# A change to a kernel

A Trainium2 kernel in raw Bass. Each change is traced through the code before it is run; then its result is given, and at the end why.

## The inputs

From the reference program:

~~~python
D_MODEL = 1024
BATCH = 1
SEQ = 512
DEPTH = 1
N_Q_HEADS = 16
N_KV_HEADS = 4
HEAD_DIM = 64
WINDOW = 128
ATTN_BLOCK = 128
ROPE_THETA = 500000.0
ROPE_DIM = HEAD_DIM // 4
HGRN_HEADS = 8
HGRN_DK = 128
HGRN_DV = 128
HGRN_CHUNK = 64
D_FF = 2816
ATTN_WIDTH = N_Q_HEADS * HEAD_DIM
KV_WIDTH = N_KV_HEADS * HEAD_DIM
HGRN_KWIDTH = HGRN_HEADS * HGRN_DK
HGRN_VWIDTH = HGRN_HEADS * HGRN_DV
IN_WIDTHS = (ATTN_WIDTH, KV_WIDTH, KV_WIDTH, HGRN_KWIDTH, HGRN_KWIDTH, HGRN_VWIDTH, HGRN_VWIDTH, D_MODEL, D_MODEL)
D_IN = sum(IN_WIDTHS)
DEEPNORM_ALPHA = (2 * DEPTH) ** 0.25
DEEPNORM_BETA = (8 * DEPTH) ** -0.25
LN_EPS = 1e-5
RMS_EPS = 1e-6
NEG_INF = -1e30
_first_inputs = first_inputs
_narrow_inputs = first_inputs
MIX_WIDTH = D_MODEL // 2
N_BRANCH = 4
EPS = 1e-6
RWKV_HEAD_DIM = 64
RWKV_HEADS = MIX_WIDTH // RWKV_HEAD_DIM
RWKV_DECAY_LORA = 64
RWKV_A_LORA = 64
RWKV_G_LORA = 128
RWKV_DECAY_SCALE = 0.6065306597
RWKV_GN_EPS = 64e-5
GLA_HEADS = 4
GLA_DV = MIX_WIDTH
def setup_inputs(seed=0):
    out = dict(first_inputs(seed))
    for name, value in second_inputs(seed + 1).items():
        if name != "x":
            out[name + "_2"] = value
    for name, value in third_inputs(seed + 2).items():
        if name != "x":
            out[name + "_3"] = value
    return out
def setup_inputs(seed=0):
    import zlib
    import numpy as np
    out = dict(_drawn_inputs(seed))
    spreads = {}
    factors = {'mlstm_i_bias_2': 200.0,
     'gm_ln_g_3': 25.336,
     'gm_ln_b_3': 27.659,
     'gm_b_s_3': 25.994,
     'fox_b_f_3': 46.544,
     'final_norm_g_3': 21.509,
     'ffn_norm_g_3': 3.215,
     'ffn_conv_b_3': 3.1,
     'fox_w_qkvf_3': 8.0,
     'fox_w_o_3': 8.0}
    for name, (base, spread) in spreads.items():
        noise = np.random.default_rng([zlib.crc32(name.encode()), seed]).standard_normal(out[name].shape)
        drawn = base * np.exp(spread * noise) if base else spread * noise
        out[name] = __import__('jax').numpy.asarray(drawn.astype(out[name].dtype))
    for name, factor in factors.items():
        out[name] = (out[name] * factor).astype(out[name].dtype)
    return out
~~~

## The kernel

This version passes the check below. Parts that the changes do not touch are left out, as marked.

~~~python
from contextlib import ExitStack
import math
import numpy as np
import concourse.bass as bass
from concourse import mybir
F32 = mybir.dt.float32
F32R = mybir.dt.float32r
ACT = mybir.ActivationFunctionType
ALU = mybir.AluOpType
AX_X = mybir.AxisListType.X
P = 128
S = 512
TT = S // P
D = 1024
DT = D // P
# ... lines 16 to 38 left out
    for base in (0, 64):
# ... lines 40 to 45 left out
        block = (s // (2 * half)) == (t // (2 * half))
# ... lines 47 to 53 left out
    for base in (0, 8, 64, 72):
# ... lines 55 to 81 left out
LINE = 128
def room(nc, stack, name, shape, dtype):
    t = stack.enter_context(nc.sbuf_tensor(name, shape, dtype))
    fill = -((4 * math.prod(shape[1:]) + 31) // 32 * 32) % LINE // 4
    if fill:
        stack.enter_context(nc.sbuf_tensor(f"{name}_fill", [P, fill], dtype))
    return t
class Stage:
# ... lines 90 to 98 left out
    def sb(self, name, shape, dtype=F32):
        return room(self.nc, self.stack, f"{self.name}_{name}", shape, dtype)
    def ps(self, name, shape):
        return self.stack.enter_context(self.nc.psum_tensor(f"{self.name}_{name}", shape, F32))
    def sem(self, name):
        self.sems.append(self.stack.enter_context(self.nc.semaphore(f"{self.name}_{name}")))
        return self.sems[-1]
class InOrder:
    def __init__(self, eng, sem):
        self.eng, self.sem, self.base, self.n = eng, sem, 0, 0
# ... lines 109 to 117 left out
        self.sem, self.names = sem, names.split()
        assert len(set(self.names)) == len(self.names)
    def wait(self, eng, name, r=0):
# ... lines 121 to 130 left out
        self.sem, self.even = sem, names.split()
# ... lines 132 to 135 left out
    def wait(self, eng, name, r=0):
# ... lines 137 to 145 left out
def tile_cols(k):
    return slice(k * P, (k + 1) * P)
class Ctx:
    def __init__(self, nc, table, column, ring):
        self.nc, self.table, self.column, self.ring = nc, table, column, ring
    def tab(self, name, part=P):
        at, width = TABLE_AT[name]
        return self.table[0:part, at:at + width]
    def col(self, name, i=0, n=1):
        at = COLUMN_AT[name] + i
# ... lines 156 to 158 left out
        self.hi, self.lo = of or (make(f"{name}_hi", shape, F32R), make(f"{name}_lo", shape, F32R))
        self.value = self.hi.bitcast(F32) if hasattr(self.hi, "bitcast") else self.hi[:].bitcast(F32)
# ... lines 161 to 163 left out
    def comes(self, sem, base, step=1):
# ... lines 165 to 171 left out
class Ring:
    RAW, SLOTS = 2, 3
    LOADED, READY = 4, 2
    def __init__(self, nc, stack):
        self.nc = nc
        self.raw = stack.enter_context(nc.sbuf_tensor("w_raw", [P, self.RAW, D], F32))
        self.hi = stack.enter_context(nc.sbuf_tensor("w_hi", [P, self.SLOTS, D], F32R))
        self.lo = stack.enter_context(nc.sbuf_tensor("w_lo", [P, self.SLOTS, D], F32R))
        self.hi_value = self.hi[:, :, :].bitcast(F32)
        self.landed = [stack.enter_context(nc.semaphore(f"w_landed{j}")) for j in range(self.RAW)]
        self.rounded, self.parted, self.used = (stack.enter_context(nc.semaphore(f"w_{n}")) for n in ("rounded", "parted", "used"))
        self.sources, self.taken, self.base, self.end = [], 0, 0, 0
    def add(self, source):
        s = self.taken
        if s < len(self.sources):
            assert repr(self.sources[s]) == repr(source), (s, self.sources[s], source)
        else:
            self.sources.append(source)
        self.taken += 1
        return s
    def follow(self, sources):
        assert self.taken == len(self.sources)
        self.base, self.end = self.end, self.taken
        self.sources.extend(sources)
        self.first_load, self.last_load = self.base + (self.LOADED if self.base else 0), self.end + len(sources)
        self.first_part, self.last_part = self.base + (self.READY if self.base else 0), self.end + (self.READY if sources else 0)
    def clear(self):
        for sem in (*self.landed, self.rounded, self.parted, self.used):
            self.nc.gpsimd.sem_clear(sem)
    def load(self, sp, s):
        if s < self.first_load or s >= self.last_load:
            return
        source = self.sources[s]
        if s >= self.RAW:
            sp.wait_ge(self.parted, s - self.RAW + 1)
        sp.dma_start(self.raw[:, s % self.RAW, 0:source.shape[-1]], source).then_inc(self.landed[s % self.RAW], 16)
# ... lines 208 to 220 left out
    def round(self, act, s):
        if self.mine(s):
            raw, hi, _, _ = self.views(s)
            self.wait_room(act, s)
            act.activation(hi, raw, ACT.Copy).then_inc(self.rounded, 1)
    def rest(self, eng, s):
        if self.mine(s):
            raw, _, lo, value = self.views(s)
# ... lines 229 to 239 left out
    def parts(self, pool):
        for s in range(self.first_part, self.last_part):
            raw, hi, _, _ = self.views(s)
            self.wait_room(pool, s)
            pool.tensor_copy(hi, raw).then_inc(self.rounded, 1)
            self.rest(pool, s)
    def products(self, pe, s, out, x, kt, ks, k0=0, start=True, stop=True, fresh=False):
        slot = s % self.SLOTS
# ... lines 248 to 257 left out
class Ahead:
    def __init__(self, st, c, x, w_d, n, inbox, banks, bias=None):
        self.c, self.x, self.n, self.ring = c, x, n, c.ring
        self.inbox, self.banks, self.bias = inbox, banks, bias or {}
        self.per = len(inbox)
        self.moved = st.sem("moved")
        self.pieces = {}
    def add(self, r, m, source):
        self.pieces[r, m] = self.ring.add(source)
# ... lines 267 to 284 left out
    def move(self, act, r, m):
        act.wait_ge(self.ring.used, self.pieces[r, m] + 1)
        bank = self.banks[m % len(self.banks)]
        if m in self.bias:
            act.activation(self.inbox[m], bank, ACT.Identity, bias=self.bias[m](r)).then_inc(self.moved, 1)
        else:
# ... lines 291 to 306 stand in the diff
        ident_r, masks_r = st.sb("ident_r", [P, P], F32R), st.sb("masks_r", [P, 2, P], F32R)
        top, nmax, rsum, esink, rinv = (st.sb(n, [P, units]) for n in ("top", "nmax", "rsum", "esink", "rinv"))
        sc, tr, o, pj = st.ps("sc", [P, 3, S]), st.ps("tr", [P, 2, S]), st.ps("o", [P, S]), st.ps("pj", [P, 2, S])
# ... lines 310 to 318 stand in the diff
        c.ring.follow(following)
        fetch = {3: 0, 6: 1, 7: 2} if group == 1 else {3: 0, 7: 1, 11: 2, 15: 3}
        halves = [slice(64 * h, 64 * h + 64) for h in range(2)]
        def unit(u):
            return u // 8, u % 8 // 2, u % 2
        with nc.Block() as block:
            @block.sync
            def _(sp):
                c.ring.load_from(sp, c.ring.base)
            @block.tensor
            def _(pe):
                pe.wait_ge(masked, 3)
                def body(p, first, last_round):
                    if rope:
                        ahead.landed(pe, p, group)
                        if not first:
# ... lines 335 to 346 stand in the diff
                    for t in range(TT):
                        last = pe.transpose(tr[:, 1, tile_cols(t)], box[:, group + 1, tile_cols(t)], c.tab("ident"))
                    last.then_inc(vturned, 1)
                    if not last_round:
                        for share in range(2):
# ... lines 352 to 359 stand in the diff
                            pe.wait_ge(exped, units * p + u - 2)
                        elif not first:
                            pe.wait_ge(exped, units * p)
                        k0, n = spans[i][0] * P, len(spans[i]) * P
                        pe.matmul(sc[:, u % 3, 0:n], qz[:, 2 * g + h, tile_cols(i)], kk[:, h % keys, k0:k0 + n], start=True, stop=False)
                        if rope and i:
                            pe.matmul(sc[:, u % 3, 0:P], ident_r[:, :], masks_r[:, 1, :], start=False, stop=False)
                        pe.matmul(sc[:, u % 3, n - P:n], ident_r[:, :], masks_r[:, 0, :], start=False,
                                  stop=True).then_inc(scored, 1)
                    for u in range(3):
                        scores(u)
                    pe.wait_ge(v_ready, 2 * (p + 1))
                    for u in range(units):
# ... lines 373 to 379 left out
                            last = pe.transpose(tr[:, u % 2, tile_cols(b)], prob[:, u % 2, tile_cols(b)], c.tab("ident"))
# ... lines 381 to 383 left out
                        if h:
                            pe.wait_ge(copied, units * p + u + 1)
                            if i == 0 and not (first and g == 0):
                                pe.wait_ge(stored, group * p + g)
                            n = len(spans[i])
                            for b2 in range(2):
                                for b in range(n):
                                    last = pe.matmul(o[:, tile_cols(i)], vz[:, b2, spans[i][b], :],
                                                     probT[:, (u - 1 + b2) % 4, tile_cols(b)],
                                                     start=b2 == 0 and b == 0, stop=b2 == 1 and b == n - 1)
                            last.then_inc(weighed, 1)
                each_round(pairs, body)
            @block.gpsimd
            def _(pool):
# ... lines 398 to 404 stand in the diff
                    if not first:
                        act.wait_ge(scored, units * p)
                        act.wait_ge(weighed, units // 2 * p)
                    if not rope:
                        ahead.landed(act, p)
                        for m in range(2 * group):
# ... lines 411 to 421 stand in the diff
                                       ACT.Copy).then_inc(v_ready, 1)
                    if sinks is not None:
                        q(act.activation(sink[:, :], sinks(2 * group * p, 2 * group), ACT.Copy))
                    def exps(u):
                        g, i, h = unit(u)
                        n = len(spans[i]) * P
                        act.wait_ge(maxed, units * p + u + 1)
                        if sinks is not None:
                            q(act.activation(esink[:, u:u + 1], sink[:, 2 * g + h:2 * g + h + 1], ACT.Exp, bias=nmax[:, u:u + 1]))
                        if not first or u >= 2:
                            act.wait_ge(transposed, units * p + u - 1)
                        act.activation(prob[:, u % 2, 0:n], sc[:, u % 3, 0:n], ACT.Exp, scale=scale,
                                       bias=nmax[:, u:u + 1], accum_out=rsum[:, u:u + 1]).then_inc(exped, 1)
                    def copies(u):
                        n = len(spans[unit(u)[1]]) * P
                        act.wait_ge(transposed, units * p + u + 1)
                        if not first or u >= 4:
                            act.wait_ge(weighed, units // 2 * p + u // 2 - 1)
                        act.activation(probT[:, u % 4, 0:n], tr[:, u % 2, 0:n], ACT.Copy).then_inc(copied, 1)
                    def store(g):
                        act.wait_ge(weighed, units // 2 * p + 4 * (g + 1))
                        if not first or g:
                            act.wait_ge(parted, group * p + g)
                        act.activation(out[:, :], o[:, :], ACT.Copy).then_inc(stored, 1)
# ... lines 446 to 461 left out
            def _(dve):
                dve.memset(qz[:, :, :], 0.0).then_inc(zeroed, 1)
                dve.memset(vz[:, :, :, :], 0.0).then_inc(zeroed, 1)
                dve.memset(kk[:, :, :], 0.0).then_inc(zeroed, 1)
                dve.tensor_copy(ident_r[:, :], c.tab("ident")).then_inc(masked, 1)
# ... lines 467 to 489 stand in the diff
                            dve.wait_ge(scored, units * p)
                        for m in range(group + 1):
                            dve.wait_ge(turned, (group + 1) * p + m + 1)
                            q(dve.tensor_tensor(rq[:, :], sc[:, 2 - m, :], c.tab("sin"), ALU.mult))
                            q(dve.tensor_tensor(box[:, m, :], box[:, m, :], c.tab("cos"), ALU.mult))
                            if m < group:
                                for half, n in zip(halves, (2 * m, 2 * m + 1)):
                                    last = dve.tensor_tensor(qz[half, n, :], box[half, m, :], rq[half, :], ALU.add)
                                    last.then_inc(q_ready, 1)
                                dve.wait_ge(q_ready, 2 * group * p + 2 * m + 2)
                            else:
                                dve.tensor_tensor(kk[:, 0, :], box[:, m, :], rq[:, :], ALU.add).then_inc(k_ready, 1)
                    def maxima(u):
# ... lines 503 to 508 left out
                        else:
                            q(dve.tensor_scalar(top[:, u:u + 1], top[:, u:u + 1], scale,
                                                sinks(2 * group * p + 2 * g + h), ALU.mult, ALU.max))
                            dve.tensor_scalar(nmax[:, u:u + 1], top[:, u:u + 1], -1.0, None, ALU.mult).then_inc(maxed, 1)
                    def normalise(u):
                        n = len(spans[unit(u)[1]]) * P
                        dve.wait_ge(exped, units * p + u + 1)
                        if sinks is not None:
                            q(dve.tensor_tensor(rsum[:, u:u + 1], rsum[:, u:u + 1], esink[:, u:u + 1], ALU.add))
                        q(dve.reciprocal(rinv[:, u:u + 1], rsum[:, u:u + 1]))
                        dve.tensor_scalar(prob[:, u % 2, 0:n], prob[:, u % 2, 0:n], rinv[:, u:u + 1], None,
                                          ALU.mult).then_inc(normed, 1)
# ... lines 521 to 528 stand in the diff
                            store(group * p + u // 8 - 1)
                        normalise(u)
                        if u + 2 < units:
                            maxima(u + 2)
# ... lines 533 to 538 stand in the diff
    q(act.activation(u, v, ACT.Abs))
    q(act.activation(u, u, ACT.Exp, scale=-1.0))
    return act.activation(u, u, ACT.Ln, bias=1.0)
def causal_conv(dve, q, out, pad, taps, weight, bias, done=None):
    q(dve.tensor_scalar(out, pad[:, 0:S], weight(0), bias, ALU.mult, ALU.add))
    for i in range(1, taps):
        last = dve.scalar_tensor_tensor(out, pad[:, i:i + S], weight(i), out, ALU.mult, ALU.add)
# ... lines 546 to 555 left out
    def wait(self, eng, name, r, i=None):
        i = self.per[name] - 1 if i is None else i
        eng.wait_ge(self.sems[name], r * self.per[name] + i + 1)
def rwkv(c, name, x, w_d, up_d, y, lora, keep, kept, spare, gate_d, part_out, pad, following):
    nc = c.nc
    with Stage(nc, name) as st:
# ... lines 562 to 572 left out
        landed, achain, chain, pre, stowed, zeroed = (st.sem(n) for n in ("landed", "achain", "chain", "pre", "stowed", "zeroed"))
# ... lines 574 to 580 left out
        ring, gate_left = c.ring, st.sem("gate_left")
        ahead = Ahead(st, c, x, w_d, 4, [pad[:, n, 1:] for n in range(3)], [b[7][:, :]])
        beside = {}
# ... lines 584 to 600 left out
            def _(sp):
                sp.dma_start(up[:, :, :, :], up_d.rearrange("r p n f -> p r n f")).then_inc(landed, 16)
                sp.dma_start(kept, keep).then_inc(stowed, 16)
                ring.load_from(sp, ring.base)
                sp.wait_ge(stowed, 16)
# ... lines 606 to 636 left out
                            last = pe.transpose(b[out][:, tile_cols(t)], src[:, tile_cols(t)], c.tab("ident"))
# ... lines 638 to 642 left out
                            last = pe.transpose(b[3 * h][:, tile_cols(t)], inv[:, h, t, :], c.tab("ident"))
# ... lines 644 to 852 left out
                        ev.done(dve.tensor_tensor(inv[:, h, :, :], wide("ident"), level[:, h, :, :], ALU.subtract), "inv0")
# ... lines 854 to 916 left out
                    ev.done(dve.tensor_tensor(y.lo[:, p, :], kn[:, :], y.value[:, p, :], ALU.subtract), "stored")
# ... lines 918 to 920 left out
    def __init__(self, c, st, on_pool=False):
        self.c, self.st, self.ring, self.on_pool = c, st, c.ring, on_pool
        self.acc, self.stat = st.ps("acc", [P, self.BANKS, S]), st.ps("stat", [P, 2, S])
        self.done = st.sem("done")
        self.achain, self.dchain = st.sem("achain"), st.sem("dchain")
# ... lines 926 to 941 left out
        self.first, self.n = flow.tiles, len(tiles)
        flow.tiles += len(tiles)
        self.pieces, self.banks, self.freed, self.ends = [], [], [], []
        for t, pieces in enumerate(tiles):
# ... lines 946 to 954 left out
    def sem(self, name):
        return self.flow.st.sem(f"{self.name}_{name}")
    def acc(self, t, bank=0):
        return self.flow.acc[:, self.banks[t][bank], :]
    def tensor(self, pe, after=None):
# ... lines 960 to 996 left out
    def __init__(self, flow, name, w_d, x, hidden, n, gate, together=1):
# ... lines 998 to 1011 left out
    def __init__(self, flow, name, w_d, x, hidden, n, rs, pad, gate, conv, gate_w, gate_b, val_w=None, val_b=None):
        super().__init__(flow, name, [[Piece(part, x, w_d[t, :, part, :], DT) for part in range(2)] for t in range(n)])
        self.hidden, self.rs, self.pad, self.gate, self.conv = hidden, rs, pad, gate, conv
# ... lines 1015 to 1076 left out
    def __init__(self, flow, name, w_d, src, kt, x, alpha, total, squares, sq, landed=None):
# ... lines 1078 to 1100 left out
    def __init__(self, flow, name, before, x, rs, small, g, b, pair=None, squares=None, sq=None):
        self.flow, self.name, self.before, self.x, self.pair, self.rs, self.small = flow, name, before, x, pair, rs, small
        self.g, self.b, self.squares, self.sq = g, b, squares, sq
        self.first = flow.tiles
# ... lines 1105 to 1107 left out
        self.stated, self.msq, self.varied, self.rooted, self.centred, self.scaled, self.normed, self.hid, self.squared, self.summed = (
            flow.st.sem(f"{name}_{n}") for n in
            ("stated", "msq", "varied", "rooted", "centred", "scaled", "normed", "hid", "squared", "summed"))
# ... lines 1111 to 1165 left out
    def __init__(self, flow, name, w_d, src, kt, x, squares, sq, g=None, pair=None, gf=None, squares_f=None, landed=None):
# ... lines 1167 to 1212 left out
    def __init__(self, flow, name, before, squares, rs, count, width=D):
        self.flow, self.before, self.squares, self.rs, self.count, self.width = flow, before, squares, rs, count, width
# ... lines 1215 to 1230 left out
        self.flow, self.before, self.r1, self.rs = flow, before, r1, rs
# ... lines 1232 to 1245 left out
        f, r1, rs = self.flow, self.r1, self.rs
# ... lines 1247 to 1257 left out
        self.flow, self.x, self.n, self.rs, self.g, self.pair, self.tmp = flow, x, n, rs, g, pair, tmp
        self.first = flow.tiles
# ... lines 1260 to 1279 left out
    def __init__(self, flow, name, w_d, x, n, out, rs=None, tmp=None, func=None, together=1):
        super().__init__(flow, name, [row_pieces(0, x, w_d[t], DT) for t in range(n)], together)
        self.rs, self.out, self.tmp, self.func, self.made = rs, out, tmp, func, self.sem("made")
# ... lines 1283 to 1310 left out
        self.hid, self.parted = flow.st.sem(f"{name}_hid"), flow.st.sem(f"{name}_parted")
# ... lines 1312 to 1318 left out
class Values:
    CHUNKS, PIECES = 4, 4
    def __init__(self, flow, name, w_d, x, rs, column, v, rows):
        self.flow, self.x, self.rs, self.column, self.v, self.rows = flow, x, rs, column, v, rows
        self.first, self.s0, self.banks, self.freed = flow.tiles, flow.ring.taken, [], []
# ... lines 1324 to 1333 left out
        self.made, self.gelued, self.turned, self.placed = (
            flow.st.sem(f"{name}_{n}") for n in ("made", "gelued", "turned", "placed"))
# ... lines 1336 to 1341 left out
            last = pe.transpose(f.stat[:, 1, tile_cols(t)], self.rs[:, tile_cols(t)], f.c.tab("ident"))
        last.then_inc(self.turned, 1)
    def place(self, dve):
        dve.wait_ge(self.turned, 1)
        first = self.flow.stat[:, 1, :].rearrange("p (t f) -> p t f", t=TT)[:, :, 0:1]
        dve.tensor_copy(self.column[:, :, :], first).then_inc(self.placed, 1)
    def tensor(self, pe, after=None):
        f, ring = self.flow, self.flow.ring
# ... lines 1350 to 1393 left out
        self.flow, self.v, self.rows, self.u, self.ws, self.bs = flow, v, rows, u, ws, bs
# ... lines 1395 to 1411 left out
    def load(self, sp, bs_d, ws_d, free):
        sp.wait_ge(self.flow.done, free)
        for h in range(2):
            sp.dma_start(self.bs[h], bs_d[:, 4 * h:4 * h + 4, :]).then_inc(self.landed, 16)
            sp.dma_start(self.ws[h], ws_d[:, 4 * h:4 * h + 4, :]).then_inc(self.landed, 16)
# ... lines 1417 to 1622 left out
    def sem(self, name):
        return self.side.st.sem(f"{self.name}_{name}")
# ... lines 1625 to 1702 left out
class Chunked(Branch):
# ... lines 1704 to 1720 left out
    TOGETHER = 1
    def rows(self, h):
        return slice(0, P) if self.TOGETHER == 1 else slice(64 * (h % 2), 64 * (h % 2) + 64)
# ... lines 1724 to 1859 left out
class Gla(Chunked):
    LOG, RATE, TOGETHER = ACT.Copy, 1.0 / 16, 2
# ... lines 1862 to 2059 left out
    def place(self, i):
        return (3 * (i % 2), 1, 2)
    def scores(self, b, j):
        at = S - P if j == 3 else 0
        return b[(1, 2, 3, 2)[j]][:, at:at + S - j * P]
# ... lines 2065 to 2131 left out
    def picks(self, dve, i):
        for h in range(2):
            pick_row(dve, self.c, self.pick[:, h, :], 2 * i + 8 + h).then_inc(self.picked, 1)
# ... lines 2135 to 2187 left out
        def place(name, make):
            with ExitStack() as s:
                return make(lambda n, shape: room(nc, s, f"{name}_{n}", shape, F32))
# ... lines 2191 to 2236 left out
            def _(sp):
                gla.sync(sp, a["gla_fup"])
                c.ring.load_from(sp, c.ring.base)
            @block.tensor
            def _(pe):
                lanes.tensor_move(pe, b)
                side.tensor(pe, first * DT)
                lanes.tensor_turn(pe, b)
                lanes.tensor_ends(pe, b)
                gla.tensor(pe, b)
                ml.tensor(pe, b)
                sd.tensor(pe, b)
            @block.gpsimd
            def _(pool):
                c.ring.parts(pool)
            @block.scalar
            def _(act):
                q = InOrder(act, achain)
                side.scalar(act, 1)
                lanes.scalar(act, q, b)
                side.scalar(act, first - 1)
                gla.scalar(act, q, b)
                ml.scalar(act, q, b, gla)
                sd.scalar(act, q, b, ml)
# ... lines 2261 to 2304 left out
            def _(sp):
                c.ring.load_from(sp, c.ring.base)
            @block.tensor
            def _(pe):
                side.tensor(pe, first * DT)
                hg.tensor(pe, b)
            @block.gpsimd
            def _(pool):
                c.ring.parts(pool)
            @block.scalar
            def _(act):
                q = InOrder(act, achain)
                hg.scalar_first(act)
                side.scalar(act, first)
                hg.scalar(act, q, b)
            @block.vector
            def _(dve):
                q = InOrder(dve, dchain)
                hg.vector_first(dve, q)
                hg.zero(dve)
                side.vector(dve, q, first)
                hg.vector(dve, q, b)
# ... lines 2327 to 2342 left out
            def _(sp):
                ring.load(sp, 0)
                ring.load(sp, 1)
                for n in range(4):
                    sp.dma_start(x[:, 2 * n:2 * n + 2, :], a["x"][:, 2 * n:2 * n + 2, :]).then_inc(x_landed[n], 16)
                for s in (2, 3):
                    ring.load(sp, s)
                sp.dma_start(c.table[:, :], a["table"]).then_inc(landed, 16)
                sp.dma_start(c.column[:, :], a["column"]).then_inc(landed, 16)
                ring.load_from(sp, 4)
            @block.tensor
            def _(pe):
                up.tensor(pe)
                down.tensor(pe)
                pe.wait_ge(landed, 32)
                ln.tensor(pe)
                first.tensor(pe)
# ... lines 2360 to 2406 left out
            def _(sp):
                c.ring.load_from(sp, c.ring.base)
            @block.tensor
            def _(pe):
                mg.tensor(pe)
                wo.tensor(pe)
                ln2.tensor(pe)
                up.tensor(pe)
                down.tensor(pe)
                ln3.tensor(pe)
                root.tensor(pe)
                narrow.tensor(pe)
                first.tensor(pe)
# ... lines 2420 to 2495 left out
            def _(sp):
                for k in range(DT):
                    sp.dma_start(x[:, k, :], kept[:, k, :]).then_inc(x_back[k], 16)
                    ring.load(sp, ring.base + k)
                for s in range(ring.base + DT, gmv.s0):
                    ring.load(sp, s)
                gms.load(sp, a["gm_bs"], a["gm_ws"], down.first)
                ring.load_from(sp, gmv.s0)
# ... lines 2504 to 2545 left out
            def _(pool):
                ring.rests(pool)
# ... lines 2548 to 2578 left out
def last_ffn(c, a, x, xn, y, hidden, w, rs, out_d):
    nc = c.nc
    with Stage(nc, "s4") as st:
        f = Flow(c, st)
        finished, stored = st.sem("finished"), st.sem("stored")
# ... lines 2584 to 2593 left out
            def _(sp):
                c.ring.load_from(sp, c.ring.base)
                for k in range(DT):
                    sp.wait_ge(finished, k + 1)
                    sp.dma_start(out_d[:, k, :], x[:, k, :]).then_inc(stored, 16)
                sp.wait_ge(stored, 16 * DT)
            @block.tensor
            def _(pe):
                wo.tensor(pe)
                up.tensor(pe, {0: root.tensor})
                down.tensor(pe)
                root_f.tensor(pe)
            @block.scalar
            def _(act):
                q = InOrder(act, f.achain)
                c.ring.round_first(act)
                wo.scalar(act)
                root.scalar(act, q)
                up.scalar(act)
                down.scalar(act)
                root_f.scalar(act, q)
# ... lines 2615 to 2627 left out
def build(nc, a, out_d):
    with ExitStack() as keep:
        def sb(name, shape, stack=keep):
            return room(nc, stack, name, shape, F32)
        def pair(name, tiles_, stack):
            return Pair(lambda n, shape, dtype: stack.enter_context(nc.sbuf_tensor(n, shape, dtype)), name, [P, tiles_, S])
        keep.enter_context(nc.sbuf_tensor("first_fill", [P, 8], F32))
# ... lines 2635 to 2640 left out
        with ExitStack() as blocks:
            xn, rs = pair("xn", DT, blocks), sb("rs", [P, S], blocks)
            with ExitStack() as s:
                sb("y_held", [P, 2 * DT * S], s)
                box_a = sb("box_a", [P, 4, S], s)
# ... lines 2646 to 2652 left out
            with ExitStack() as s:
# ... lines 2654 to 2658 left out
                attention(c, "att", xn, a["att_w"], y_a, [[0], [0, 1], [1, 2], [2, 3]], 2,
                          qb=lambda p: c.col("att_qb", p), kb=lambda r: c.col("att_kb", r), vb=lambda r: c.col("att_vb", r),
                          sinks=lambda h, n=1: c.col("sinks", h, n), rope=True, box=box_a,
                          following=[a["hg_w"][0, :, m, :] for m in range(4)])
# ... lines 2663 to 2670 left out
            with ExitStack() as s:
                half = lambda n: s.enter_context(nc.sbuf_tensor(n, [P, FT, S], F32R))
# ... lines 2673 to 2705 left out
                hidden0 = pair("hidden40", 2 * DT, s)
            with ExitStack() as s:
                sb("held3", [P, 2 * FT * S], s)
                w = Scratch(lambda n, shape: sb(f"{n}3", shape, s))
                mixer_end(c, a, x, xn, y_0, y_s, part, gates, merged, hidden, w, m, mixed, hidden0, rs, kept, box_a,
# ... lines 2711 to 2718 stand in the diff
                last_ffn(c, a, x, xn, y, hidden, w, rs, out_d)
        ring.clear()
def lay_out(i):
    i = {k: np.asarray(v) for k, v in i.items()}
# ... lines 2723 to 2760 left out
    r2, k2, v2, wlo, alo, glo, gq, gk, gv, gf, go, mqk, mv, mi, mf, mo, sz, sx, sb_, sc, sdt, fg = np.split(w, np.cumsum(
# ... lines 2762 to 2850 left out
~~~

## The check

Each version is built for the chip and then run in the instruction-level simulator with its race detector on. The run must end, and the outputs must be finite and agree with the reference within bounds. A version can fail by a data race, a semaphore race, a deadlock, NaN or inf, wrong values, a read of memory that it has not written, or a refusal by the build. The simulator fills memory that was never written with NaN and refuses most reads of bytes that still belong to an earlier tile.

## Change 1, to the kernel above

~~~diff
--- before.py
+++ after.py
@@ -291,16 +291,16 @@
             act.activation(self.inbox[m], bank, ACT.Copy).then_inc(self.moved, 1)
     def landed(self, eng, r, m=None):
         self.wait_moved(eng, r * self.per if m is None else (r - 1) * self.per + m + 1)
-def attention(c, name, x, w_d, y, spans, group, qb=None, kb=None, vb=None, sinks=None, forget=None, rope=False, box=None, following=()):
+def attention(c, name, x, w_d, y, spans, group, qb=None, kb=None, vb=None, sinks=None, rope=False, box=None, following=()):
     nc = c.nc
     scale = 0.125
     pairs, units = DT // group, 8 * group
-    keys = 1 if forget is None else 2
+    keys = 1
     with Stage(nc, name) as st:
         st.sb("box_held", [P, group + 2, S])
         qz, vz = st.sb("qz", [P, 2 * group, S]), st.sb("vz", [P, 2, TT, P])
         kk = st.sb("kk", [P, keys, S])
-        rq, pick = st.sb("rq", [P, S]), st.sb("pick", [P, 2, P])
+        rq = st.sb("rq", [P, S])
         out = st.sb("out", [P, S])
         prob, probT = st.sb("prob", [P, 2, S]), st.sb("probT", [P, 4, S])
         sink = st.sb("sink", [P, 2 * group])
@@ -310,9 +310,9 @@
         masked = st.sem("masked")
         vturned, zeroed, parted, outed, turned, q_ready, k_ready, v_ready = (
             st.sem(n) for n in ("vturned", "zeroed", "parted", "outed", "turned", "q_ready", "k_ready", "v_ready"))
-        scored, maxed, exped, normed, transposed, copied, weighed, stored, chain, achain, rows_made, rows_here, picked = (
+        scored, maxed, exped, normed, transposed, copied, weighed, stored, chain, achain = (
             st.sem(n) for n in ("scored", "maxed", "exped", "normed", "transposed", "copied", "weighed", "stored",
-                                "chain", "achain", "rows_made", "rows_here", "picked"))
+                                "chain", "achain"))
         bias = {m: (lambda r, m=m: qb(r * group + m)) for m in range(group)} | {group: kb, group + 1: vb} if qb else {}
         ahead = Ahead(st, c, x, w_d, pairs, [box[:, m, :] for m in range(group + 2)], [pj[:, m, :] for m in range(2)], bias)
         ahead.add_all(w_d)
@@ -335,12 +335,6 @@
                             pe.wait_ge(exped, units * p)
                         for m in range(group + 1):
                             pe.matmul(sc[:, 2 - m, :], c.tab("rot"), box[:, m, :], start=True, stop=True).then_inc(turned, 1)
-                    if forget is not None:
-                        pe.wait_ge(picked, 2 * (p + 1))
-                        if not first:
-                            pe.wait_ge(exped, units * p)
-                        for h in range(2):
-                            pe.matmul(sc[:, 1 + h, :], pick[:, h, :], forget[:, :], start=True, stop=True).then_inc(rows_made, 1)
                     ahead.landed(pe, p)
                     if not first:
                         pe.wait_ge(copied, units * p)
@@ -352,8 +346,6 @@
                             ahead.tensor_share(pe, p + 1, share, units)
                     pe.wait_ge(q_ready, 2 * group * (p + 1))
                     pe.wait_ge(k_ready, keys * (p + 1))
-                    if forget is not None:
-                        pe.wait_ge(rows_here, 2 * (p + 1))
                     def scores(u):
                         g, i, h = unit(u)
                         if u >= 3:
@@ -398,7 +390,7 @@
                 c.ring.parts(pool)
             @block.scalar
             def _(act):
-                act.wait_ge(zeroed, 3 if forget is None else 5)
+                act.wait_ge(zeroed, 3)
                 act.preload_act_table_set("exp_and_others")
                 q = InOrder(act, achain)
                 def body(p, first, last_round):
@@ -411,11 +403,6 @@
                             act.activation(qz[halves[m % 2], m, :], box[halves[m % 2], m // 2, :], ACT.Copy).then_inc(q_ready, 1)
                         for h in range(keys):
                             act.activation(kk[halves[h], h, :], box[halves[h], group, :], ACT.Copy).then_inc(k_ready, 1)
-                    if forget is not None:
-                        for h in range(2):
-                            row = slice(64 - 64 * h, 65 - 64 * h)
-                            act.wait_ge(rows_made, 2 * p + h + 1)
-                            act.activation(kk[row, h, :], sc[row, 1 + h, :], ACT.Copy).then_inc(rows_here, 1)
                     act.wait_ge(vturned, p + 1)
                     for h in range(2):
                         act.activation(vz[:, h, :, halves[h]], tr[:, 1, :].rearrange("p (t f) -> p t f", t=TT)[:, :, halves[h]],
@@ -467,23 +454,12 @@
                 for n, mask in enumerate(("mask_diag", "mask_prev")):
                     dve.tensor_copy(masks_r[:, n, :], c.tab(mask)).then_inc(masked, 1)
                 dve.wait_ge(zeroed, 3)
-                if forget is not None:
-                    for h in range(2):
-                        dve.memset(qz[64 - 64 * h:65 - 64 * h, h, :], 1.0).then_inc(zeroed, 1)
-                    dve.wait_ge(zeroed, 5)
                 q = InOrder(dve, chain)
                 def store(pair):
                     dve.wait_ge(stored, pair + 1)
                     dve.tensor_copy(y.hi[:, pair, :], out[:, :]).then_inc(outed, 1)
                     dve.wait_ge(outed, pair + 1)
                     dve.tensor_tensor(y.lo[:, pair, :], out[:, :], y.value[:, pair, :], ALU.subtract).then_inc(parted, 1)
-                def picks(p, first=False):
-                    if not first:
-                        dve.wait_ge(rows_made, 2 * p)
-                    for h in range(2):
-                        pick_row(dve, c, pick[:, h, :], 2 * p + h).then_inc(picked, 1)
-                if forget is not None:
-                    picks(0, True)
                 def body(p, first, last_round):
                     if rope:
                         if not first:
@@ -521,8 +497,6 @@
                     maxima(0)
                     maxima(1)
                     for u in range(units):
-                        if u == 4 and forget is not None and not last_round:
-                            picks(p + 1)
                         if u == 1 and not first:
                             store(group * p - 1)
                         if u % 8 == 2 and u > 8:
@@ -533,6 +507,244 @@
                     if last_round:
                         store(group * p + group - 1)
                 each_round(pairs, body)
+def forgetting(c, name, x, w_d, y, forget, box, following):
+    nc = c.nc
+    scale, pairs, units = 0.125, DT, 8
+    with Stage(nc, name) as st:
+        st.sb("box_held", [P, 3, S])
+        qz, kk, vz = st.sb("qz", [P, 2, 2, S]), st.sb("kk", [P, 2, 2, S]), st.sb("vz", [P, 2, 2, TT, P])
+        out, prob, probT = st.sb("out", [P, S]), st.sb("prob", [P, 2, S]), st.sb("probT", [P, 4, S])
+        ident_r, mask_r = st.sb("ident_r", [P, P], F32R), st.sb("mask_r", [P, P], F32R)
+        top, nmax, rsum, rinv = (st.sb(n, [P, pairs * units]) for n in ("top", "nmax", "rsum", "rinv"))
+        sc, tr, o, pj = st.ps("sc", [P, 3, S]), st.ps("tr", [P, 2, S]), st.ps("o", [P, S]), st.ps("pj", [P, 2, S])
+        rows_here = [st.sem(f"rows_here{q}") for q in range(2)]
+        cleared, one, masked, q_ready, k_ready, v_moved, vturned, v_ready = (
+            st.sem(n) for n in ("cleared", "one", "masked", "q_ready", "k_ready", "v_moved", "vturned", "v_ready"))
+        scored, topped, maxed, exped, inverted, normed, transposed, copied, weighed, stored, outed, parted = (
+            st.sem(n) for n in ("scored", "topped", "maxed", "exped", "inverted", "normed", "transposed", "copied", "weighed",
+                                "stored", "outed", "parted"))
+        pieces = {(p, m): c.ring.add(w_d[p, :, m, :]) for p in range(1, pairs) for m in range(3)}
+        c.ring.follow(following)
+        last = pairs * units
+        halves = [slice(64 * h, 64 * h + 64) for h in range(2)]
+        ones = [slice(64 - 64 * h, 65 - 64 * h) for h in range(2)]
+        def blocks(U):
+            return U % units // 2 + 1
+        def pieces_of(p):
+            return [(p, m, k) for m in range(3) for k in range(DT)]
+        def beside(p, u):
+            if p + 1 == pairs:
+                return []
+            return pieces_of(p + 1)[4 * u:4 * u + 4] if u < 4 else pieces_of(p + 1)[8 + 2 * u:10 + 2 * u]
+        def slot(p, n):
+            return (9 * p + n) % 2
+        def wait_slot(eng, p, n):
+            if n == 1:
+                p_, n_ = p - 1, units
+            elif n == 0:
+                p_, n_ = p - 1, units - 1
+            else:
+                p_, n_ = p, n - 2
+            if p_ >= 0:
+                if n_ == 0:
+                    eng.wait_ge(v_ready, 2 * (p_ + 1))
+                else:
+                    eng.wait_ge(copied, units * p_ + n_)
+        with nc.Block() as block:
+            @block.sync
+            def _(sp):
+                def rows(p):
+                    if p < 2:
+                        sp.wait_ge(cleared, 6 * p + 4)
+                    else:
+                        sp.wait_ge(scored, units * (p - 1))
+                    for h in range(2):
+                        sp.dma_start(kk[ones[h], p % 2, h, :], forget[2 * p + h:2 * p + h + 1, :]).then_inc(rows_here[p % 2], 16)
+                rows(0)
+                for s in range(c.ring.base, c.ring.last_load):
+                    at = s - c.ring.base
+                    if at % 3 == 0 and 3 <= at < 3 * pairs:
+                        rows(at // 3)
+                    c.ring.load(sp, s)
+            @block.tensor
+            def _(pe):
+                def fill(p, u):
+                    for q, m, k in beside(p, u):
+                        if k == 0:
+                            if m == 0:
+                                pe.wait_ge(k_ready, 2 * q)
+                            elif m == 1 and q > 1:
+                                pe.wait_ge(v_moved, q - 1)
+                            elif m == 2:
+                                pe.wait_ge(q_ready, 2 * q + 2)
+                        c.ring.products(pe, pieces[q, m], pj[:, (3 * q + m) % 2, :], x, DT, [k])
+                def turn_values(p):
+                    if p:
+                        pe.wait_ge(v_moved, p)
+                    wait_slot(pe, p, 0)
+                    for t in range(TT):
+                        done = pe.transpose(tr[:, slot(p, 0), tile_cols(t)], box[:, 2, tile_cols(t)], c.tab("ident"))
+                    done.then_inc(vturned, 1)
+                def scores(U):
+                    p, h = U // units, U % 2
+                    n, i = blocks(U) * P, blocks(U) - 1
+                    if U % units == 0:
+                        pe.wait_ge(rows_here[p % 2], 32 * (p // 2 + 1))
+                        pe.wait_ge(q_ready, 2 * (p + 1))
+                        pe.wait_ge(k_ready, 2 * (p + 1))
+                    if U >= 3:
+                        pe.wait_ge(exped, U - 2)
+                    pe.matmul(sc[:, U % 3, 0:n], qz[:, p % 2, h, tile_cols(i)], kk[:, p % 2, h, 0:n], start=True, stop=False)
+                    pe.matmul(sc[:, U % 3, n - P:n], ident_r[:, :], mask_r[:, :], start=False, stop=True).then_inc(scored, 1)
+                def weigh(U):
+                    p, i = U // units, blocks(U) - 1
+                    pe.wait_ge(copied, U + 1)
+                    pe.wait_ge(v_ready, 2 * (p + 1))
+                    if i == 0 and p:
+                        pe.wait_ge(stored, p)
+                    for h in range(2):
+                        for b in range(i + 1):
+                            done = pe.matmul(o[:, tile_cols(i)], vz[:, p % 2, h, b, :], probT[:, (U - 1 + h) % 4, tile_cols(b)],
+                                             start=h == 0 and b == 0, stop=h == 1 and b == i)
+                    done.then_inc(weighed, 1)
+                fill(0, 0)
+                turn_values(0)
+                pe.wait_ge(masked, 2)
+                for U in range(3):
+                    scores(U)
+                for U in range(last):
+                    p, u = U // units, U % units
+                    if U:
+                        fill(p, u)
+                    if U and u == 0:
+                        turn_values(p)
+                    pe.wait_ge(normed, U + 1)
+                    wait_slot(pe, p, u + 1)
+                    for b in range(blocks(U)):
+                        done = pe.transpose(tr[:, slot(p, u + 1), tile_cols(b)], prob[:, U % 2, tile_cols(b)], c.tab("ident"))
+                    done.then_inc(transposed, 1)
+                    if U + 3 < last:
+                        scores(U + 3)
+                    if U and U % 2 == 0:
+                        weigh(U - 1)
+                weigh(last - 1)
+            @block.gpsimd
+            def _(pool):
+                for q in range(2):
+                    for h in range(2):
+                        pool.memset(kk[halves[1 - h], q, h, :], 0.0).then_inc(cleared, 1)
+                        pool.memset(qz[halves[1 - h], q, h, :], 0.0).then_inc(cleared, 1)
+                    pool.wait_ge(cleared, 6 * q + 4)
+                    for h in range(2):
+                        pool.memset(vz[:, q, h, :, halves[1 - h]], 0.0).then_inc(cleared, 1)
+                    pool.wait_ge(cleared, 6 * q + 6)
+                c.ring.parts(pool)
+            @block.scalar
+            def _(act):
+                act.preload_act_table_set("exp_and_others")
+                def queries(p):
+                    act.wait_ge(c.ring.used, pieces[p, 0] + 1)
+                    if p >= 2:
+                        act.wait_ge(scored, units * (p - 1))
+                    for h in range(2):
+                        act.activation(qz[halves[h], p % 2, h, :], pj[halves[h], 3 * p % 2, :], ACT.Copy).then_inc(q_ready, 1)
+                def keys(p):
+                    act.wait_ge(c.ring.used, pieces[p, 1] + 1)
+                    if p >= 2:
+                        act.wait_ge(scored, units * (p - 1))
+                    for h in range(2):
+                        act.activation(kk[halves[h], p % 2, h, :], pj[halves[h], (3 * p + 1) % 2, :], ACT.Copy).then_inc(k_ready, 1)
+                def values(p):
+                    act.wait_ge(c.ring.used, pieces[p, 2] + 1)
+                    act.wait_ge(vturned, p)
+                    act.activation(box[:, 2, :], pj[:, (3 * p + 2) % 2, :], ACT.Copy).then_inc(v_moved, 1)
+                def place(p):
+                    act.wait_ge(vturned, p + 1)
+                    if p >= 2:
+                        act.wait_ge(weighed, units // 2 * (p - 1))
+                    turned = tr[:, slot(p, 0), :].rearrange("p (t f) -> p t f", t=TT)
+                    for h in range(2):
+                        act.activation(vz[:, p % 2, h, :, halves[h]], turned[:, :, halves[h]], ACT.Copy).then_inc(v_ready, 1)
+                def exps(U):
+                    n = blocks(U) * P
+                    act.wait_ge(maxed, U + 1)
+                    if U >= 2:
+                        act.wait_ge(transposed, U - 1)
+                    act.activation(prob[:, U % 2, 0:n], sc[:, U % 3, 0:n], ACT.Exp, scale=scale, bias=nmax[:, U:U + 1],
+                                   accum_out=rsum[:, U:U + 1]).then_inc(exped, 1)
+                def norms(U):
+                    n = blocks(U) * P
+                    act.wait_ge(inverted, U + 1)
+                    act.activation(prob[:, U % 2, 0:n], prob[:, U % 2, 0:n], ACT.Copy, scale=rinv[:, U:U + 1]).then_inc(normed, 1)
+                def copies(U):
+                    n = blocks(U) * P
+                    act.wait_ge(transposed, U + 1)
+                    if U >= 4:
+                        act.wait_ge(weighed, U // 2 - 1)
+                    act.activation(probT[:, U % 4, 0:n], tr[:, slot(U // units, U % units + 1), 0:n], ACT.Copy).then_inc(copied, 1)
+                def store(p):
+                    act.wait_ge(weighed, units // 2 * (p + 1))
+                    if p:
+                        act.wait_ge(parted, p)
+                    act.activation(out[:, :], o[:, :], ACT.Copy).then_inc(stored, 1)
+                for h in range(2):
+                    act.activation(qz[halves[h], 0, h, :], box[halves[h], 0, :], ACT.Copy).then_inc(q_ready, 1)
+                place(0)
+                exps(0)
+                exps(1)
+                norms(0)
+                for U in range(last):
+                    p, u = U // units, U % units
+                    if U and u == 0:
+                        place(p)
+                    if u == 1 and p:
+                        store(p - 1)
+                    copies(U)
+                    if U + 1 < last:
+                        norms(U + 1)
+                    if U + 2 < last:
+                        exps(U + 2)
+                    if p + 1 < pairs:
+                        if u == 1:
+                            queries(p + 1)
+                        if u == 3:
+                            keys(p + 1)
+                        if u == 7:
+                            values(p + 1)
+                store(pairs - 1)
+            @block.vector
+            def _(dve):
+                for h in range(2):
+                    dve.tensor_copy(kk[halves[h], 0, h, :], box[halves[h], 1, :]).then_inc(k_ready, 1)
+                dve.tensor_copy(ident_r[:, :], c.tab("ident")).then_inc(masked, 1)
+                dve.tensor_copy(mask_r[:, :], c.tab("mask_diag")).then_inc(masked, 1)
+                for q in range(2):
+                    dve.wait_ge(cleared, 6 * q + 4)
+                    for h in range(2):
+                        dve.memset(qz[ones[h], q, h, :], 1.0).then_inc(one, 1)
+                def split(p):
+                    dve.wait_ge(stored, p + 1)
+                    dve.tensor_copy(y.hi[:, p, :], out[:, :]).then_inc(outed, 1)
+                    dve.wait_ge(outed, p + 1)
+                    dve.tensor_tensor(y.lo[:, p, :], out[:, :], y.value[:, p, :], ALU.subtract).then_inc(parted, 1)
+                def maxima(U):
+                    n = blocks(U) * P
+                    dve.wait_ge(scored, U + 1)
+                    dve.tensor_reduce(top[:, U:U + 1], sc[:, U % 3, 0:n], AX_X, ALU.max).then_inc(topped, 1)
+                    dve.wait_ge(topped, U + 1)
+                    dve.tensor_scalar(nmax[:, U:U + 1], top[:, U:U + 1], -scale, None, ALU.mult).then_inc(maxed, 1)
+                def invert(U):
+                    dve.wait_ge(exped, U + 1)
+                    dve.reciprocal(rinv[:, U:U + 1], rsum[:, U:U + 1]).then_inc(inverted, 1)
+                maxima(0)
+                maxima(1)
+                for U in range(last):
+                    if U % units == 2 and U > units:
+                        split(U // units - 1)
+                    invert(U)
+                    if U + 2 < last:
+                        maxima(U + 2)
+                split(pairs - 1)
 def pick_row(dve, c, out, row):
     return dve.tensor_scalar(out, c.tab("ones"), c.table[:, bass.ds(row + TABLE_AT["ident"][0], 1)], None, ALU.mult)
 def log_sigmoid_act(act, q, u, v):
@@ -2711,8 +2923,7 @@
                           [a["fox_w"][1, :, m, :] for m in range(3)] + [a["fox_w"][2, :, 0, :]])
             with ExitStack() as s:
                 y = pair("y_fox", DT, s)
-                attention(c, "fox", xn, a["fox_w"], y, [list(range(i + 1)) for i in range(TT)], 1, forget=rs, box=box_a,
-                          following=[a["fox_o"][t] for t in range(4)])
+                forgetting(c, "fox", xn, a["fox_w"], y, rs, box_a, [a["fox_o"][t] for t in range(4)])
             with ExitStack() as s:
                 hidden = pair("hidden41", 2 * DT, s)
                 w = Scratch(lambda n, shape: sb(f"{n}4", shape, s))
~~~

### Trace

1. Hunks in order.
 - `attention` loses `forget`: `keys = 1`, and `pick`, `rows_made`, `rows_here` and `picked` go.
 - PE loses the row-broadcast matmuls into `sc[:, 1 + h, :]` and the `rows_here` wait.
 - ACT's initial wait becomes `zeroed, 3`; its row copies go.
 - DVE loses the two memsets of 1.0, the wait for 5, and `picks`.
 - New `forgetting`: two-deep `qz`, `kk`, `vz`; PSUM `sc` 3, `tr` 2, `o` 1, `pj` 2; semaphores including `cleared`, `one`, `rows_here[2]`; all five queues rewritten.
 - The fox call now goes to `forgetting`.

2. Removal in `attention`. Does a remaining wait lose its increments? The three zeroing memsets give `zeroed` 3, and both ACT and DVE wait for 3. The other users of `rows_made`, `rows_here` and `picked` went with them. The remaining printed call has `rope=True` and no `forget`. This closes.

3. Ring. `pieces` adds fox_w[1] m 0..2, then fox_w[2] m 0, matching the four sources announced by the preceding stage. There are 21 pieces plus four following, so `at` runs 0..24. `rows(at // 3)` fires at 3, 6, ..., 21, giving p 1..7, and `rows(0)` is separate. All eight pairs are covered.

4. PSUM has 3+2+1+2 = 8 banks, all of them. SBUF growth is about 9.5 KiB, but the total cannot be formed because constants and outer buffers are left out.

5. `pj` reuse. Piece index 3q+m alternates banks; its earlier occupant is index 3q+m-2. For m=0 that is keys of q-1, waited by `k_ready, 2 * q`. For m=1 it is values of q-1, waited by `v_moved, q - 1`. For m=2 it is queries of q, waited by `2 * q + 2`. `beside` gives k-steps 0..15 over u 0..3 and 16..23 over u 4..7, so queries at u=1, keys at u=3 and values at u=7 follow their last products. Bank reuse closes.

6. `k_ready` has two incrementers: DVE for pair 0, ACT later. Can ACT satisfy the early wait for 2? `keys(1)` waits on `used` for piece (1,1), whose products PE issues after `fill(0, 0)` has waited for `k_ready` 2. DVE's increments therefore come first. Closed.

7. `tr` reuse. Slot (9p+n)%2 was last used two positions earlier. For p=1,n=0 that is position 7 of pair 0, unit 6, and `copied` 7 is required. For n=1 it is unit 7, `copied` 8. For n=2 it is the value turn, `v_ready` 2(p+1). Each wait matches. `box[:, 2, :]` is overwritten by `values(p)` only after `vturned, p`, and is turned again after `v_moved, p`. Closed.

8. `sc`, `prob`, `probT`, `o`. `scores(3)` waits `exped` 1, and `exps(0)` itself follows `maxed` 1, so both readers of bank 0 have finished. `exps(2)` waits `transposed` 1. `copies(4)` waits `weighed` 1, and `weigh(1)` read units 0 and 1. `weigh(9)` waits `stored` 1 before reusing `o`. `store(1)` waits `parted` 1. At the end, `store(7)` waits `weighed` 32 and `split(7)` waits `stored` 8. All hold.

9. Deadlock? At U=8, PE needs `v_moved` 1, made by ACT at the end of iteration 7 after PE's `fill(0, 7)`. `scores(8)` is issued in iteration 5, while `keys(1)` ended ACT's iteration 3. DVE's `split(0)` at U=10 waits for ACT's `store(0)` in iteration 9, whose inputs are `maxima(10)` from DVE iteration 8 and `invert(9)`. No cycle appears.

10. Forget rows. `kk[ones[h], p % 2, h, :]` is partition 64 for h=0 and 0 for h=1, inside the half zeroed by Pool. `rows(0)` waits `cleared` 4 and `rows(1)` waits 10. Later, `rows(p)` waits `scored` 8(p-1), covering the last read of pair p-2. Two DMAs give 32 per pair on its parity's semaphore, and PE waits 32, 32, 64, 64, up to 128. The Trainium skill's DMA page says that only the full increment shows that the data landed; here the wait takes the full sum of both. Closed.

11. Zeroing of `vz`. PE has no direct wait on `cleared`. Is `weigh(1)` ordered after the memsets for q=0? DVE waits `cleared` 10 before `maxima(0)`; Pool passed `cleared` 6 before issuing the q=1 memsets. The chain maxed, exped, normed, transposed, copied leads to `weigh(1)`. That orders q=0. For q=1, the `cleared` wait for 12 precedes `c.ring.parts(pool)`. Whether `products` waits for those parts is in omitted lines; nothing here needs to rest on it.

12. The one row in `qz`. Who orders `dve.memset(qz[ones[h], q, h, :], 1.0).then_inc(one, 1)` before PE reads it? `scores(0)` reads `qz[:, 0, 0, 0:128]` over all 128 partitions, including row 64. `scores(1)` reads `qz[:, 0, 1, ...]`, including row 0. Before these, in the printed lines, PE has waited for:
 - `k_ready` 2, from DVE copies issued before the memsets.
 - `masked` 2, also incremented before the memsets.
 - `rows_here[0]` 32, from sync DMAs after Pool's `cleared` 4.
 - `q_ready` 2, from ACT copies.
 None follows the DVE memset. The semaphore `one` is named at creation and at its increment, and no queue in the wholly printed `forgetting` waits for it.

13. Could another chain carry it? DVE's first increment after those memsets is `topped` in `maxima(0)`, itself waiting for `scored` 1, which is after `scores(0)`. So no DVE progress can reach the first score. After `cleared` 4, DVE's memset and the sync DMA start independently; the DMA is likely slower, which would give right values, but this is timing, not order. `scores(2)` is likewise issued before any wait on `exped`. From `scores(3)` on, `exped` 1 depends on `maxed` 1, after all the memsets in DVE's stream; hence the q=1 rows are behind a DVE event.

14. Does Pool's zeroing make the row a read of unwritten memory? Row 64 lies in the half memset to zero, and `rows_here[0]` implies `cleared` 4, so those bytes are at least zero. Losing the race would drop the forget term; no NaN follows.

15. Other operands. The ACT copy with `scale=rinv[:, U:U + 1]` uses a per-partition scale, which the Trainium skill's ScalarE page allows; `inverted` orders that value. Pool touches only SBUF, and the DMAs move SBUF to SBUF.

16. Weighing. Bank reuse, ring order and the deadlock checks close. The missing edge is between DVE's 1.0 memset of `qz` for q=0 and PE's first three score matmuls, on every schedule. The values may well come out right, but the race detector should report an unordered write and read of SBUF. The forecast is a data race.

Verdict before the run: it fails with a data race (chance of passing: 5 in 100).

### Result

The version failed with a data race.

~~~text
RaceCondition: Single-core race (core 0)
READ(fox_qz) without proper synchronization with prior op WRITE(fox_qz) which is DVE instruction #2425, but this READ is only synchronized with DVE instructions through #2424.
Prior Instruction I-29142 : DVE Memset wait:S[fox_cleared]>=4 out=[dt.float32@fox_qz_set+131072:[[2048, 1], [1, 512]]] mode=Const constant=1065353216  update:S[fox_one]++1
Current Instruction I-27072 :  PE Matmult wait:S[fox_k_ready]>=2 out=[dt.float32@fox_sc_set:[[1536, 128], [1, 128]]] in=[dt.float32@fox_kk_set:[[2048, 128], [1, 128]], dt.float32@fox_qz_set:[[2048, 128], [1, 128]]] start_tensor_calc=True stop_tensor_calc=False tile_size=(128, 128) tile_position=(0, 0) 
~~~

## Trying a fix

Steps 12 and 13 found this fault. The prior write, I-29142, is the `qz` memset to 1.0 at partition 64 (131072 = 64 × 2048, value bits 1065353216), DVE #2425. The PE matmul I-27072, waiting on `fox_k_ready`, is ordered only through #2424. PE needs a wait on `one`.

~~~diff
--- before.py
+++ after.py
@@ -611,4 +611,5 @@
                 turn_values(0)
                 pe.wait_ge(masked, 2)
+                pe.wait_ge(one, 4)
                 for U in range(3):
                     scores(U)
~~~

DVE raises `one` once for each of its four `qz` memsets, so a wait for 4 before the first three scores orders both parities and leaves no increment uncounted. The memsets need only `cleared` 4 and 10, which Pool reaches without PE, so no cycle arises. No space is added. The risk left is a later race that this first one hid; the recounted slot, row and ring waits show none, though the omitted ring methods remain unseen. Chance of passing: 90 in 100.

The patched version passed the check.

The run confirms that a wait on `one` supplies the missing order; the patched version was not run on a chip. It cures the fault but adds more order than needed: the first three scores read only `qz[:, 0]`, so 2 would do there, and DVE's parity-1 memsets were already ordered through `exped` 1. It gives up overlap between those scores and DVE's second pair of memsets. No other printed place is shown to have the same slip, but the order of Pool's zeroing of `vz[:, 1, ...]` before PE's reads rests on left-out lines.

## Why change 1 failed

The deciding rule, from the Trainium skill's overview, is that engines are ordered only by semaphores and unsynchronised access to the same memory is a real hazard. In the old `attention`, ACT waited for `zeroed` 5, which counted the 1.0 memsets, before its `q_ready` copies, and PE waited for those. A chip could lose the forget term in the first scores, though the DMA may happen to hide it (not run).

The trace in hindsight. Steps 12 and 13 decided it, and the run of the patched version bears them out. Step 4 is false in "SBUF growth is about 9.5 KiB": `qz`, `kk` and `vz` add 12288 bytes, the removed `rq` and `pick` take off 3072, the smaller mask 512 and `sink` 128, and the statistics add 384. That gives 8960 bytes, or 8.75 KiB; it does not affect the verdict. Step 11's "nothing here needs to rest on it" is also false: `weigh(9)` reads the zeroed halves of `vz[:, 1, ...]`, and no printed wait orders it after `cleared` 12. The patched version passed with no wait for it added, so the order likely comes from the left-out lines of `products`, through the parts that Pool makes after that wait. Step 13's guess that the DMA is likely slower was not tested. Step 15's "the DMAs move SBUF to SBUF" holds for the forget rows only: `c.ring.load(sp, s)` also issues DMAs in this stage, and they load the weights from the kernel's inputs.

To carry over. When initialising writes move to another engine or a new semaphore, look for a waiter of that semaphore or another chain of waits, and check that some wait ahead of each reader's first read is ordered after the write, and not only after an earlier increment from the same engine.
